# A transformer layer with SSM, forgetting attention, cross-attention and gated FFN

A Trainium2 kernel in Tile, and a series of changes to it. Each change is traced through the code, then its result is given.

The kernel splits float32 operands into a high and a low part and forms precise products as three accumulating matmuls, as in `mm3`, with PSUM evacuated by ScalarE and VectorE and data moved by DMAs. Python generators interleave the phases: `paced` steps `fillers` beside the attention loop `fox`, and `build_a` is later stepped beside the last `out_tiles`. Tiles come from tagged pools with fixed slot counts, such as 16 for "slab", 4 for "g" and 1 each for "d" and "e", and a slot passes on when every access of its holder is done. Semaphores follow from data dependencies. `behind()` adds edges that queue instructions after `last[-1]` on that instruction's engine.

## The inputs

The reference program's inputs, by name, type and shape:

~~~text
x: float32 [1, 1024, 1024]
mem: float32 [1, 256, 1024]
mix_pre_g: float32 [1024]
w_in: float32 [1024, 2056]
ssm_a_re: float32 [32, 64]
ssm_a_im: float32 [32, 64]
ssm_log_dt: float32 [32]
ssm_b_re: float32 [32, 64, 16]
ssm_b_im: float32 [32, 64, 16]
ssm_c_re: float32 [32, 16, 64]
ssm_c_im: float32 [32, 16, 64]
ssm_d: float32 [512]
ssm_glu_w: float32 [512, 512]
ssm_glu_b: float32 [512]
fox_f_bias: float32 [8]
ssm_out_g: float32 [512]
fox_out_g: float32 [512]
w_out: float32 [1024, 1024]
mix_post_g: float32 [1024]
xa_pre_g: float32 [1024]
mem_g: float32 [1024]
xa_wq: float32 [1024, 1024]
xa_wkv: float32 [1024, 2048]
xa_wo: float32 [1024, 1024]
xa_post_g: float32 [1024]
ffn_pre_g: float32 [1024]
w_gate: float32 [1024, 2816]
w_up: float32 [1024, 2816]
w_down: float32 [2816, 1024]
ffn_post_g: float32 [1024]
~~~

## The kernel

This version passes the check below. Parts that the changes do not touch are left out, as marked.

~~~python
from contextlib import ExitStack
import concourse.bass as bass
import concourse.tile as tile
from concourse import mybir
from concourse.masks import make_identity
from concourse._compat import with_exitstack
F32 = mybir.dt.float32
F32R = mybir.dt.float32r
BF16 = mybir.dt.bfloat16
AF = mybir.ActivationFunctionType
ALU = mybir.AluOpType
PSUM = bass.MemoryType.PSUM
DRAM = bass.MemoryType.DRAM
P = 128
S = 1024
D = 1024
KT = D // P
NT = S // P
EPS = 1e-6
NEG = -1e30
NH = 8
NG = 32
NP = NG // 2
L = 8
NC = S // L
XH = 4
NF = 22
TWO_PI = 6.283185307179586
C1 = 6.28125
C2 = TWO_PI - C1
MAGIC = 12582912.0
RATE = 0.98
HP = 16 * (L - 1)
V1_AT = (2, 1, 1, 1, 1)
HID = ("11", "12", "22", "S1", "S2", "S3", "S4")
EVB = 13
OPB = 10
OUT_ORDER = (3, 4, 5, 6, 7, 0, 1, 2)
EARLY = 3
WARM = 11
def bc(ap, axis, n):
    ap = ap.unsqueeze(axis)
    shape = list(ap.shape)
    shape[axis] = n
    return ap.broadcast_to(shape)
@with_exitstack
def layer(ctx: ExitStack, tc: tile.TileContext, a, out):
    nc = tc.nc
    dve, act, pool, pe, sp = nc.vector, nc.scalar, nc.gpsimd, nc.tensor, nc.sync
    const = ctx.enter_context(tc.tile_pool(name="const", bufs=1))
    small = ctx.enter_context(tc.tile_pool(name="small", bufs=3))
    slabp = ctx.enter_context(tc.tile_pool(name="slabp", bufs=16))
    front = ctx.enter_context(ExitStack())
    t4 = front.enter_context(tc.tile_pool(name="t4", bufs=1))
    rawp = front.enter_context(tc.tile_pool(name="rawp", bufs=2))
    whlp = front.enter_context(tc.tile_pool(name="whlp", bufs=3))
    psg = ctx.enter_context(tc.tile_pool(name="psg", bufs=4, space=PSUM))
    two = ctx.enter_context(ExitStack())
    pss = two.enter_context(tc.tile_pool(name="pss", bufs=2, space=PSUM))
    dram = ctx.enter_context(tc.tile_pool(name="dram", bufs=1, space=DRAM))
    def slab(shape, dt=F32R):
        return slabp.tile(shape, dt, name="slab", tag="slab")
    def whl(shape, dt=F32R):
        return whlp.tile(shape, dt, name="whl", tag="whl")
    def raw(shape):
        return rawp.tile(shape, F32, name="raw", tag="raw")
    def g_ps(shape):
        return psg.tile(shape, F32, name="g", tag="g")
    def s_ps(shape):
        return pss.tile(shape, F32, name="s", tag="s")
    def sm(n, name):
        return small.tile([P, n], F32, name=name, tag=name)
    ident = const.tile([P, P], F32, name="ident")
    make_identity(nc, ident)
    identb = const.tile([P, P], BF16, name="identb")
    dve.tensor_copy(identb, ident)
    ones = const.tile([P, 1], F32, name="ones")
    dve.memset(ones, 1.0)
    epsc = const.tile([P, 2], F32, name="epsc")
    for i in range(2):
        dve.memset(epsc[:, i:i + 1], (EPS, 4 * EPS)[i])
    maskb = const.tile([P, P], BF16, name="maskb")
# ... lines 83 to 85 left out
    gains = const.tile([P, 5, KT], F32, name="gains")
    with tc.high_priority(offset=2 * 5000):
        sp.dma_start(out=gains, in_=a["gains"])
    g_mix, g_xa, g_mem, g_out, g_pre_ffn = (gains[:, i, :] for i in range(5))
    glub = const.tile([P, 4], F32, name="glub")
    sp.dma_start(out=glub, in_=a["glu_b"])
    dve.tensor_scalar(out=glub, in0=glub, scalar1=0.5, scalar2=None, op0=ALU.mult)
    r_s = const.tile([P, NT], F32, name="r_s")
    r_f = const.tile([P, NT], F32, name="r_f")
    fb = const.tile([8, 1], F32, name="fb")
    sp.dma_start(out=fb, in_=a["f_bias"])
    def split(hi, lo, src, mul=None, lo_eng=None):
        first = act.activation(out=hi, in_=src, func=AF.Copy, scale=1.0 if mul is None else mul)
        if mul is None:
            (lo_eng or dve).tensor_tensor(out=lo, in0=src, in1=hi.bitcast(F32), op=ALU.subtract)
        else:
            dve.scalar_tensor_tensor(out=lo, in0=src, scalar=mul, in1=hi.bitcast(F32),
                                     op0=ALU.mult, op1=ALU.subtract)
        return first
    def mm3(ps, lh, ll, rh, rl, first, last):
        pe.matmul(ps, lh, rh, start=first, stop=False)
        pe.matmul(ps, lh, rl, start=False, stop=False)
        pe.matmul(ps, ll, rh, start=False, stop=last)
    def rsqrt_mean(r, ss, n, eps=EPS, ahead=None):
        w = r.shape[1]
# ... lines 111 to 118 left out
        act.activation(out=y, in_=ss, func=AF.Ln, scale=1.0 / n, bias=bias)
        last = act.activation(out=y, in_=y, func=AF.Exp, scale=-0.5)
        dve.tensor_scalar(out=v, in0=ss, scalar1=-0.5 / n, scalar2=half, op0=ALU.mult, op1=ALU.add)
        if w == 1:
            dve.scalar_tensor_tensor(out=t, in0=y, scalar=v, in1=y, op0=ALU.mult, op1=ALU.mult)
        else:
            dve.tensor_tensor(out=t, in0=y, in1=y, op=ALU.mult)
            dve.tensor_tensor(out=t, in0=t, in1=v, op=ALU.mult)
        done = dve.scalar_tensor_tensor(out=r, in0=t, scalar=1.5, in1=y, op0=ALU.add, op1=ALU.mult)
        return last, done
    boost = 5000
    stA, stB, stC = pool, pool, pool
    def tables(name):
        tc.keep_in_program_order(act.preload_act_table_set(name))
    def load_w(src, shape, first=0, stage=None):
        w = tt(stage, [P, D]) if stage else raw([P, D])
        hl = whl([P, 2, D])
        if not first:
            with behind() if stage else ExitStack():
                sp.dma_start(out=w, in_=src)
        for cs in (slice(0, first), slice(first, D)):
            if cs.start < cs.stop:
                if first:
                    sp.dma_start(out=w[:, cs], in_=src[:, cs])
                with tc.high_priority(offset=boost):
                    split(hl[:, 0, cs], hl[:, 1, cs], w[:, cs])
        v = hl.rearrange("p t (a b) -> p t a b", b=shape)
        return v[:, 0], v[:, 1]
    def row_bcast(r, n):
        rb = t2t([P, n * P]) if n == 2 else tt("d", [P, n * P])
        ps = (s_ps if n > 4 else g_ps)([P, n * P])
        for j in range(n):
            pe.transpose(ps[:, j * P:(j + 1) * P], r[:, j:j + 1].broadcast_to([P, P]), ident)
        for j in range(0, n, 4):
            cs = slice(j * P, min(j + 4, n) * P)
            act.activation(out=rb[:, cs], in_=ps[:, cs], func=AF.Copy)
        return rb
    qk_d = dram.tile([8, 2, P, S], F32, name="qk_d")
    v_d = dram.tile([NT, P, 512], F32, name="v_d")
    h_d = dram.tile([16, NG, HP + P], F32, name="h_d")
    T_d = dram.tile([2, P, 16 * P], F32, name="T_d")
    nc_d = dram.tile([NH, S], F32, name="nc_d")
    t1_d = dram.tile([L, NC, D], F32, name="t1_d")
    kv_d = dram.tile([16, P, 256], F32, name="kv_d")
    x1_d = dram.tile([NT, P, D], F32, name="x1_d")
    x2_d = dram.tile([NT, P, D], F32, name="x2_d")
    t_d = dram.tile([8, P, 4, 512], F32, name="t_d")
    hs_d = dram.tile([len(HID), NF // 2, P, 512], F32, name="hs_d")
    wt_d = dram.tile([NF // 2, P, 2, 2, 512], F32, name="wt_d")
    wd_d = dram.tile([2, 2, NF // 2, P, 512], F32, name="wd_d")
    BUFS = {"a": 2, "b": 2, "c": 3, "d": 1, "e": 1, "t2": 3, "yt": 2}
    def tt(tag, shape=None, dt=F32):
        return t4.tile(shape or [P, S], dt, name=tag, tag=tag, bufs=BUFS[tag])
    def t2t(shape, dt=F32):
        return tt("t2", shape, dt)
    def x_fetch(xts, k, n=1):
        x2t = slab([P, 2, S], F32) if k % 2 == 0 else xts[-1][0]
        xts.append((x2t, x2t[:, k % 2]))
        for cs in (slice(i * S // n, (i + 1) * S // n) for i in range(n)):
            sp.dma_start(out=xts[k][1][:, cs], in_=a["xT"][k * P:(k + 1) * P, cs])
    def x_split(xts, xs, k, n=1):
        for cs in (slice(i * S // n, (i + 1) * S // n) for i in range(n)):
            hi = split(xs[0][k][:, cs], xs[1][k][:, cs], xts[k][1][:, cs], g_mix[:, k:k + 1])
        return hi
    def x_square(xts, acc, k):
        if k == 0:
            act.activation(out=acc, in_=xts[k][1], func=AF.Square)
        else:
            sq = tt("b")
            act.activation(out=sq, in_=xts[k][1], func=AF.Square)
            dve.tensor_tensor(out=acc, in0=acc, in1=sq, op=ALU.add)
    def by_chunk(x):
        return x.rearrange("p (c j) -> p j c", j=L)
    def x_stats(acc):
        r = const.tile([P, L], F32, name="r_x")
        ps = s_ps([P, L])
        for j in range(L):
            pe.matmul(ps[:, j:j + 1], acc[:, j * P:(j + 1) * P], ones[:, 0:1], start=True, stop=True)
        rsqrt_mean(r, ps, D)
        return r, row_bcast(r, L)
    def token_sums(sv, sq):
        n = sv.shape[1]
        ps = g_ps([P, n])
        for j in range(n):
            pe.matmul(ps[:, j:j + 1], sq[:, j * P:(j + 1) * P], ones[:, 0:1], start=True, stop=True)
        dve.tensor_copy(sv, ps)
    def proj_tile(w, xH, xL, evac, ahead=False):
        halves = []
        for h in range(2):
            hs = slice(h * 512, (h + 1) * 512)
            ps = g_ps([P, 512])
            for k in range(KT):
                mm3(ps, w[0][:, k], w[1][:, k], xH[k][:, hs], xL[k][:, hs], k == 0, k == KT - 1)
            halves.append((h, hs, ps))
            if ahead:
                if h == 0:
                    continue
                yield
            with tc.high_priority(offset=boost):
                while halves:
                    evac(*halves.pop(0))
            yield
    def u_load(k):
        w = raw([P, 512])
        sp.dma_start(out=w, in_=a["w_u"][k])
        hl = whl([P, 2, 512])
        split(hl[:, 0], hl[:, 1], w)
        return hl
    def u_part(banks, k, w, xh, xl):
        for j, ps in enumerate(banks):
            mm3(ps, xh[:, j * P:(j + 1) * P], xl[:, j * P:(j + 1) * P], w[:, 0], w[:, 1], k == 0, k == KT - 1)
    def u_keep(us, banks):
        for j, ps in enumerate(banks):
            p = ps.rearrange("c (g i) -> c g i", i=16)
            act.activation(out=us[0][:, :, L - 1 - j], in_=p[:, 0:16], func=AF.Copy)
            done = dve.tensor_copy(us[1][:, :, L - 1 - j], p[:, 16:32])
            if j == 3:
                last = done
        return us, last
    def u_scale(us, r):
        for j in range(L):
            a_, b_ = (u[:, :, L - 1 - j] for u in us)
            act.activation(out=a_, in_=a_, func=AF.Copy, scale=r[:, j:j + 1])
            dve.tensor_scalar(out=b_, in0=b_, scalar1=r[:, j:j + 1], scalar2=None, op0=ALU.mult)
    def qk_tile(i, xH, xL, rb, ahead=False):
        hl = tt("a", [P, S], F32R)
        o = hl.bitcast(F32)
        def evac(h, hs, ps):
            dve.scalar_tensor_tensor(out=by_chunk(o)[:, 4 * h:4 * h + 4], in0=ps.rearrange("p (j c) -> p j c", j=4),
                                     scalar=-0.125 if i < 4 else 1.0,
                                     in1=rb[0][:, hs].rearrange("p (j c) -> p j c", j=4), op0=ALU.mult, op1=ALU.mult)
        yield from proj_tile(load_w(a["w_f"][i], P), xH, xL, evac, ahead)
        for h in range(2):
            hs = slice(h * 512, h * 512 + 512)
            hi = t2t([P, 512], F32R)
            split(hi, hl[:, hs], o[:, hs])
            stA.dma_start(out=qk_d[i, 0, :, hs], in_=hi.bitcast(F32))
        stA.dma_start(out=qk_d[i, 1], in_=o)
    def v_tiles(c, xH, xL, r):
        if c == 0:
            ws = load_vf()
            ftok = tt("yt", [P, NT, NH])
            gate.append(ftok)
        else:
            ws = [load_w(a["w_v"][2 * c + kk], 256) for kk in range(2)]
        n = 256 + (NH if c == 0 else 0)
        for j in range(NT):
            ts = slice(j * P, (j + 1) * P)
            ps = g_ps([P, n])
# ... lines 268 to 270 left out
            vf = t2t([P, 256])
            with tc.high_priority(offset=boost):
                act.activation(out=vf, in_=ps[:, 0:256], func=AF.Copy, scale=r[:, j:j + 1])
                if c == 0:
# ... lines 275 to 304 left out
    def cmul(o_re, o_im, x_re, x_im, y_re, y_im, t):
        dve.tensor_tensor(out=t[0], in0=x_re, in1=y_re, op=ALU.mult)
        dve.tensor_tensor(out=t[1], in0=x_im, in1=y_im, op=ALU.mult)
        dve.tensor_tensor(out=t[2], in0=x_re, in1=y_im, op=ALU.mult)
        dve.tensor_tensor(out=t[3], in0=x_im, in1=y_re, op=ALU.mult)
        dve.tensor_tensor(out=o_re, in0=t[0], in1=t[1], op=ALU.subtract)
        dve.tensor_tensor(out=o_im, in0=t[2], in1=t[3], op=ALU.add)
    def ssm():
# ... lines 313 to 323 left out
        AW = sp3[:, 0:288].rearrange("p (k t q) -> p k t q", t=2, q=16)
        AP = sp3[:, 288:672].rearrange("p (k t q) -> p k t q", t=2, q=16)
        AR = sp3[:, 672:928].rearrange("p (k t q) -> p k t q", t=2, q=16)
# ... lines 327 to 351 left out
        def powers(W, top):
            def mul(o, x, y):
                cmul(W[:, o, 0], W[:, o, 1], W[:, x, 0], W[:, x, 1], W[:, y, 0], W[:, y, 1], tm)
            mul(2, 1, 1)
            mul(3, 2, 1)
            mul(4, 2, 2)
            for k in range(5, 9):
                mul(k, k - 4, 4)
            for k in range(9, top + 1):
                mul(k, k - 1, 8)
# ... lines 362 to 390 left out
        BR, BI = bc(Bre, 2, L), bc(Bim, 2, L)
# ... lines 392 to 411 left out
        U = [slab([P, 16, NC], F32) for _ in range(2)]
# ... lines 413 to 421 left out
        V = [slab([P, NP, NC], F32) for _ in range(2)]
# ... lines 423 to 439 left out
        def outputs():
# ... lines 441 to 446 left out
            for hf in range(2):
                c_re, c_im = (slab([P, 8, 9, 16], F32) for _ in range(2))
                for qh in range(2):
# ... lines 450 to 452 left out
                    CR, CI = bc(cre[:, qs], 2, 9), bc(cim[:, qs], 2, 9)
# ... lines 454 to 546 left out
        SS = [slab([P, 16, NC], F32) for _ in range(2)]
        for hf in range(2):
# ... lines 549 to 554 left out
            C_ = [bc(c[:, qs], 2, 7) for c in (cr, ci)]
            A_ = [bc(AP[:, 1:8, t, qs].rearrange("p k q -> p q k"), 3, 16) for t in range(2)]
# ... lines 557 to 566 left out
        T = [slab([P, 16, P], F32) for _ in range(2)]
# ... lines 568 to 572 left out
    def ssm_out():
        U, T, SS, mo = ssm_made
        for s_ in range(2):
            go = slab([P, 2, L, P], F32)
            with tc.high_priority(offset=boost):
                for b in range(4):
                    ps = g_ps([P, 4, NC])
# ... lines 580 to 584 left out
                    if (s_, b) == (0, 3):
                        last.append(g_)
            yield
            for ft in range(2):
                hl = slab([P, 2, S])
                for b in range(2):
                    tp = g_ps([P, 4, NC])
                    for j in range(4):
                        pe.transpose(tp[:, j], go[:, ft, 4 * b + j], ident)
                    cs = slice(512 * b, 512 * b + 512)
                    split(hl[:, 0, cs], hl[:, 1, cs], tp.rearrange("p j c -> p (j c)"))
                gl.append(hl)
                yield
    def glu(ys):
        gw = []
        for i in range(2):
            w = raw([P, 2, 512])
            sp.dma_start(out=w, in_=a["glu_w"][i])
            hl = whl([P, 2, 2, 512])
            split(hl[:, 0], hl[:, 1], w)
            gw.append(hl)
        sv = const.tile([P, NT], F32, name="sv_s")
        acc = tt("d")
        for ct in range(4):
            cs = slice(ct * P, (ct + 1) * P)
            hl = slab([P, 2, S])
            for h in range(2):
                hs = slice(h * 512, h * 512 + 512)
# ... lines 613 to 619 left out
                dve.scalar_tensor_tensor(out=y, in0=th, scalar=1.0, in1=y, op0=ALU.add, op1=ALU.mult)
                split(hl[:, 0, hs], hl[:, 1, hs], y, g_out[:, ct:ct + 1])
                if ct == 0:
                    act.activation(out=acc[:, hs], in_=y, func=AF.Square)
                else:
                    act.activation(out=th, in_=y, func=AF.Square)
                    dve.tensor_tensor(out=acc[:, hs], in0=acc[:, hs], in1=th, op=ALU.add)
                if h == 1:
                    ys.append(hl)
                yield
        ys_stat.append((sv, acc))
    def glu_stats():
        (sv, acc), = ys_stat
        token_sums(sv, acc)
        tables("natural_log_exp_and_others")
        rsqrt_mean(r_s, sv, 512, 4 * EPS)
    def behind():
        return tc.issue_after(last[-1].ins)
    def fox(yf):
        heads, units, pts = {}, {}, {}
        def prepare(h):
            r0 = (h % 2) * 64
            qs = tt("a", [P, S], F32R)
            ka = slab([P, 2, S])
            ncb = tt("b")
            sp.dma_start(out=ncb, in_=nc_d[h:h + 1, :].broadcast_to([P, S]))
            heads[h] = (qs, ka, ncb)
            q, k = qs.bitcast(F32), ka.bitcast(F32)
            for t in range(2):
                sp.dma_start(out=q[t * 64:t * 64 + 64], in_=qk_d[h // 2, t, r0:r0 + 64])
            for rr in (0, 64):
                sp.dma_start(out=k[rr:rr + 64], in_=qk_d[4 + h // 2, :, r0:r0 + 64].rearrange("t p s -> p t s"))
        def scores(h, t):
            qs, ka, ncb = heads[h]
            ke = (t + 1) * P
            ps = s_ps([P, S])
            qt = qs[:, t * P:(t + 1) * P]
            for c0 in range(0, ke, 512):
                c1 = min(ke, c0 + 512)
# ... lines 659 to 666 left out
            dve.tensor_tensor_reduce(out=sc[:, :ke], in0=ps[:, :ke], in1=ncb[:, :ke], scale=1.0,
                                     scalar=3e38, op0=ALU.add, op1=ALU.min, accum_out=nm)
            last.append(act.activation(out=sc[:, :ke], in_=sc[:, :ke], func=AF.Exp, scale=-1.0, bias=nm, accum_out=l))
            dve.reciprocal(out=rl, in_=l)
            dve.tensor_scalar(out=sc[:, :ke], in0=sc[:, :ke], scalar1=rl, scalar2=None, op0=ALU.mult)
# ... lines 672 to 687 left out
                o = pt[:, k0:k0 + n, odd * P:(odd + 1) * P]
                if h > 1 and (t + k0 // 4) % 2:
                    dve.tensor_copy(o, tp[:, :n])
                else:
                    act.activation(out=o, in_=tp[:, :n], func=AF.Copy)
        def values(hp, qc):
            yp = g_ps([P, 256])
            nk = 2 * qc + 2
            for k in range(nk):
                c0 = P if k == nk - 1 else 0
                for hh in range(2):
                    w = vs[hp // 2][:, k, (hp % 2) * P + hh * 64:(hp % 2) * P + hh * 64 + 64]
                    pe.matmul(yp[hh * 64:hh * 64 + 64, c0:], w, pts[2 * hp + hh, qc][:, k, c0:],
                              start=k == 0, stop=k == nk - 1, tile_position=(0, 64 * hh))
            qs_ = slice(qc * 256, qc * 256 + 256)
            if qc == 0:
                yf.append(slab([P, 2, S]))
                if hp == 0:
                    totals.append(tt("e"))
            total, = totals
            hi = split(yf[hp][:, 0, qs_], yf[hp][:, 1, qs_], yp, g_out[:, 4 + hp:5 + hp])
            if (hp, qc) == (3, 3):
                last.append(hi)
            if hp == 0:
                act.activation(out=total[:, qs_], in_=yp, func=AF.Square)
            else:
                sq = tt("yt", [P, 256])
                act.activation(out=sq, in_=yp, func=AF.Square)
                pool.tensor_tensor(out=total[:, qs_], in0=total[:, qs_], in1=sq, op=ALU.add)
        def load_v(c):
            v = slab([P, NT, 256], F32)
            sp.dma_start(out=v, in_=v_d[:, :, c * 256:c * 256 + 256].rearrange("j p c -> p j c"))
            vs[c] = v
        seq = [(h, t) for h in range(NH) for t in range(NT)]
        lag = 2
        vs = {}
        prepare(0)
        load_v(0)
        for n in range(-lag, len(seq) + 1):
            if n + lag < len(seq):
                h, t = seq[n + lag]
# ... lines 729 to 737 left out
            if 0 < n:
                h, t = seq[n - 1]
                if t % 2 and h % 2:
                    values(h // 2, t // 2)
                    if h == NH - 1:
                        ready.append(t // 2)
    def out_ssm(ys):
        for cc in range(4):
            wh, wl = load_w(a["w_out_s"][cc], 256)
            for j0 in range(0, NT, 2):
                o = t2t([P, 2, 256])
                made = []
                for j in range(j0, j0 + 2):
                    ts = slice(j * P, (j + 1) * P)
                    ps = g_ps([P, 256])
                    for k in range(4):
                        mm3(ps, ys[k][:, 0, ts], ys[k][:, 1, ts], wh[:, k], wl[:, k], k == 0, k == 3)
                    made.append((j, ps))
                    if cc + j0 == 0:
                        yield
# ... lines 758 to 767 left out
    def drain(*gens):
        gens = [g for g in gens if g is not None]
        while gens:
            for g in list(gens):
                try:
                    next(g)
                except StopIteration:
                    gens.remove(g)
    def step(g, n=1):
        for _ in range(n):
            if next(g, "end") == "end":
                return
    ys, yf, gl, ys_stat, r_mem, gate, ssm_made, last = [], [], [], [], [], [], [], []
    def mem_stats():
        ss = const.tile([P, 2], F32, name="ss_mem")
        for j in range(2):
            m = raw([P, D])
            sp.dma_start(out=m, in_=a["mem"][j * P:(j + 1) * P, :])
            act.activation(out=m, in_=m, func=AF.Square, accum_out=ss[:, j:j + 1])
        r = const.tile([P, 2], F32, name="r_mem")
        rsqrt_mean(r, ss, D)
        return r
    def in_proj():
        r_mem.append(mem_stats())
        yield from k4
        for i in range(1, 4):
# ... lines 794 to 806 left out
    def paced(main, *side):
        for n, _ in enumerate(main):
            for gen, first, rate in side:
                if n >= first:
                    step(gen, int((n + 1 - first) * rate) - int((n - first) * rate))
    with tc.high_priority(offset=4 * boost):
        tables("exp_and_others")
    gs = ssm()
    step(gs)
    with tc.high_priority(offset=boost):
        xts = []
        x_fetch(xts, 0, 0)
# ... lines 819 to 821 left out
        def x_half(i):
            cs = slice(i * 512, i * 512 + 512)
            sp.dma_start(out=xts[0][1][:, cs], in_=a["xT"][0:P, cs])
            return split(xH[0][:, cs], xL[0][:, cs], xts[0][1][:, cs], g_mix[:, 0:1])
        banks = [g_ps([P, 512]) for _ in range(4)]
        banks += [b[:, h * 512:h * 512 + 512] for b in (s_ps([P, S]) for _ in range(2)) for h in range(2)]
# ... lines 828 to 835 left out
        for k in range(1, KT):
            x_fetch(xts, k)
            ws.append(u_load(k))
            x_split(xts, (xH, xL), k)
            u_part(banks, k, ws[k], xH[k], xL[k])
# ... lines 841 to 846 left out
        step(gs)
        with tc.issue_after(kept.ins):
            step(gs, 2)
        rb = []
        k4 = qk_tile(4, xH, xL, rb, ahead=True)
        step(k4)
        r_x, row = x_stats(acc_x)
        rb.append(row)
        u_scale(u_c, r_x)
    v1 = v_tiles(1, xH, xL, r_x)
# ... lines 857 to 860 left out
    def gain_row(i, tag):
        g = tt(tag)
        sp.dma_start(out=g, in_=a["post_g"][i:i + 1, :].broadcast_to([P, D]))
        return g
    def mem_load(r, out):
# ... lines 866 to 868 left out
        for k in range(0, KT, 4):
            m = raw([P, 4, 256])
            sp.dma_start(out=m, in_=a["memT"].rearrange("(k p) m -> p k m", p=P)[:, k:k + 4])
            for kk in range(4):
                with behind():
                    dve.tensor_tensor(out=m[:, kk], in0=m[:, kk], in1=rb, op=ALU.mult)
                    split(mh[:, k + kk], ml[:, k + kk], m[:, kk], g_mem[:, k + kk:k + kk + 1])
                if kk % 2:
                    yield
        out.extend((mh, ml))
    def mem_tile(i, mh, ml):
        wh, wl = load_w(a["wkv"][i], P)
        ps = g_ps([P, 256])
        for k in range(KT):
            mm3(ps, wh[:, k], wl[:, k], mh[:, k], ml[:, k], k == 0, k == KT - 1)
        o = t2t([P, 256])
        act.activation(out=o, in_=ps, func=AF.Copy)
        stB.dma_start(out=kv_d[i], in_=o)
    def fillers():
# ... lines 888 to 892 left out
        yield
        for _ in mem_load(r_mem[0], mem):
            step(rows)
            yield
        for i in range(16):
            mem_tile(i, *mem)
            yield
        yield from rows
        yield from out_weights()
        yield from out_tiles(OUT_ORDER[:EARLY], 0)
    Ah, Al = {}, {}
    def build_a(c):
        for t in range(2):
            Ah[c, t], Al[c, t] = slab([P, 4, 512]), slab([P, 4, 512])
        for h in range(2):
            hd = 2 * c + h
            kr = t2t([P, 2, 256])
            sp.dma_start(out=kr, in_=kv_d[2 * hd:2 * hd + 2].rearrange("d p m -> p d m"))
            kh = tt("e", [P, 2, 2, 256], F32R)
            split(kh[:, 0], kh[:, 1], kr)
            wq = [load_w(a["wqT"][2 * hd + d], P) for d in range(2)]
            ms = slice(h * 256, h * 256 + 256)
            for ft in range(0, KT, 2):
                ps = g_ps([P, 2, 256])
                for f in range(2):
                    for d in range(2):
                        mm3(ps[:, f], wq[d][0][:, ft + f], wq[d][1][:, ft + f], kh[:, 0, d], kh[:, 1, d], d == 0, d == 1)
                with behind():
                    for f in range(2):
                        done = split(Ah[c, ft // 4][:, ft % 4 + f, ms], Al[c, ft // 4][:, ft % 4 + f, ms], ps[:, f],
                                     g_xa[:, ft + f:ft + f + 1])
                yield
        last.append(done)
    wo, kept, totals, ready, summed, unfinished = [], {}, [], [], [], []
    sv_f = const.tile([P, NT], F32, name="sv_f")
    def x_ps(shape):
        return psx.tile(shape, F32, name="x", tag="x") if psx else g_ps(shape)
    def out_weights():
        g_mp.append(gain_row(0, "d"))
        for i in range(4):
            w = raw([P, D])
            sp.dma_start(out=w, in_=a["w_out_f"][i])
            hl = slab([P, 2, D])
            with behind():
                split(hl[:, 0], hl[:, 1], w)
            wo.append(hl)
        yield
    def out_scale(j):
        g = max(j // 2, 1)
        if g not in summed:
            summed.append(g)
            js = slice(0 if g == 1 else 2 * g, 2 * g + 2)
            token_sums(sv_f[:, js], totals[0][:, js.start * P:js.stop * P])
            rsqrt_mean(r_f[:, js], sv_f[:, js], 512)
    def out_tiles(order, n0):
        for n, j in enumerate(order, n0):
            while max(j // 2, 1) not in ready:
                yield
            ts = slice(j * P, (j + 1) * P)
            t = tt("aba"[n % 3])
            for i in range(2):
                sp.dma_start(out=t[64 * i:64 * i + 64], in_=t1_d.rearrange("j (k s) d -> s k j d", s=16)[2 * j + i])
            ss4 = sm(4, "ss4")
            for h in range(2):
                hs = slice(h * 512, h * 512 + 512)
                ps = x_ps([P, 512])
                for k in range(4):
                    mm3(ps, yf[k][:, 0, ts], yf[k][:, 1, ts], wo[k][:, 0, hs], wo[k][:, 1, hs], k == 0, k == 3)
                out_scale(j)
                dve.scalar_tensor_tensor(out=t[:, hs], in0=ps, scalar=r_f[:, j:j + 1], in1=t[:, hs], op0=ALU.mult, op1=ALU.add)
                for q in range(2 * h, 2 * h + 2):
# ... lines 964 to 966 left out
                if h == 0:
                    yield
            unfinished.append((j, t, ss4))
            if psx:
                out_finish()
            yield
    def out_finish():
        j, t, ss4 = unfinished.pop(0)
        xt = tt("c")
        sp.dma_start(out=xt, in_=a["x"][j * P:(j + 1) * P, :])
        ss, r = sm(1, "ss"), sm(1, "r")
        dve.tensor_reduce(out=ss, in_=ss4, op=ALU.add, axis=mybir.AxisListType.X)
        rsqrt_mean(r, ss, D)
        dve.scalar_tensor_tensor(out=xt, in0=t, scalar=r, in1=xt, op0=ALU.mult, op1=ALU.add)
        if j < 3:
            kept[j] = xt
        else:
            stC.dma_start(out=x1_d[j], in_=xt)
    def both_a():
        yield from build_a(0)
        yield from build_a(1)
    psx, g_mp = None, []
    gp = fillers()
    paced(fox(yf), (gp, 0, RATE))
    two.close()
    psx = ctx.enter_context(tc.tile_pool(name="psx", bufs=4, space=PSUM))
    drain(gp)
    for j in (4, 6):
        out_scale(j)
    while unfinished:
        out_finish()
    a1 = both_a()
    for _ in out_tiles(OUT_ORDER[EARLY:], EARLY):
        step(a1)
    drain(a1)
    def transpose_split(src, dst_h, dst_l):
        for k0 in range(0, KT, 4):
            tp = g_ps([P, 4, P])
            for k in range(4):
                pe.transpose(tp[:, k], src[:, (k0 + k) * P:(k0 + k + 1) * P], ident)
            split(dst_h(k0), dst_l(k0), tp)
    g_xp = gain_row(1, "d")
    r3 = const.tile([P, NT], F32, name="r3")
    xT, xr, pts, x1_read = {}, {}, {}, {}
    def xa_prep(j):
        if j in kept:
            x1 = kept.pop(j)
        else:
            x1 = tt("c")
            x1_read[j] = sp.dma_start(out=x1, in_=x1_d[j])
        ss, r = sm(1, "ss"), sm(1, "rxa")
        xT[j] = whl([P, 2, KT, P])
        act.activation(out=xT[j][:, 0].rearrange("p k t -> p (k t)"), in_=x1, func=AF.Square, accum_out=ss)
        rsqrt_mean(r, ss, D)
        dve.tensor_scalar(out=r, in0=r, scalar1=1.0 / 16.0, scalar2=None, op0=ALU.mult)
        xr[j] = x1, r
    def xa_turn(j):
        transpose_split(xr[j][0], lambda k: xT[j][:, 0, k:k + 4], lambda k: xT[j][:, 1, k:k + 4])
    def xa_scores(j, c):
# ... lines 1026 to 1028 left out
        for k in range(KT):
            mm3(o, xT[j][:, 0, k], xT[j][:, 1, k], Ah[c, k // 4][:, k % 4], Al[c, k // 4][:, k % 4], k == 0, k == KT - 1)
        stats = sm(8, "xst")
        mx, nb, l, rl = (stats[:, 2 * i:2 * i + 2] for i in range(4))
# ... lines 1033 to 1044 left out
    def xa_pt(j):
        pT = whl([P, 2, KT, P])
        transpose_split(pts[j].rearrange("p h m -> p (h m)"), lambda k: pT[:, 0, k:k + 4], lambda k: pT[:, 1, k:k + 4])
        pts[j] = pT, tt("a"), sm(2, "ss2")
    def xa_values(j, cc, between=None):
        pT, t, ss2 = pts[j]
        ops = {c: g_ps([P, 512]) for c in cc}
        with ExitStack() as stack:
            for k in range(KT):
                if k == 5 and between:
# ... lines 1055 to 1060 left out
    def xa_out(t, ss2, c, ops):
        cs = slice(c * 512, c * 512 + 512)
        act.activation(out=t[:, cs], in_=ops, func=AF.Square, accum_out=ss2[:, c:c + 1])
        dve.tensor_tensor(out=t[:, cs], in0=ops, in1=g_xp[:, cs], op=ALU.mult)
    def xa_tail(j):
# ... lines 1066 to 1069 left out
        rsqrt_mean(rr, ss2[:, 1:2], D, ahead=ss2[:, 0:1])
        n = 2 if j + 2 >= NT else 1
        for i in range(n):
            cs = slice(i * D // n, (i + 1) * D // n)
# ... lines 1074 to 1078 left out
    NAMES = ("11", "21", "22", "12", "T3", "T2", "T4", "T1")
    hB, tail, R = {}, [None, None], {}
    def hslab(name):
        hB[name] = slab([P, 4, 512]), slab([P, 4, 512])
    def hload(name, after=True):
        head = slice(0, (4 if name == "T1" else 3) * P)
        hi, lo = (x[:, :, head] for x in hB[name])
        sp.dma_start(out=lo.bitcast(F32), in_=t_d[NAMES.index(name)][:, :, head])
        with ExitStack() as stack:
            if after:
                for last in tail:
                    stack.enter_context(tc.issue_after(last.ins))
            split(hi, lo, lo.bitcast(F32))
    def ffn_turn(j):
        p, odd = j // 2, j % 2
# ... lines 1094 to 1097 left out
        for n in range(2):
# ... lines 1099 to 1101 left out
            dve.tensor_tensor(out=r[:, n], in0=tp, in1=bc(g_pre_ffn[:, 4 * n:4 * n + 4], 2, P), op=ALU.mult)
        def done(name, src):
            if direct and name != "T1":
                hi, lo = hB[name]
                split(hi[:, :, cs], lo[:, :, cs], src)
            else:
                stC.dma_start(out=t_d[NAMES.index(name)][:, :, cs], in_=src)
        if not odd:
            R[p] = r
            done("11", r[:, 0])
            done("21", r[:, 1])
            return turned
        b11, b21, b12, b22 = R[p][:, 0], R[p][:, 1], r[:, 0], r[:, 1]
        done("12", b12)
        done("22", b22)
        t = {}
        for name, x, y in (("T3", b22, b12), ("T1", b12, b11), ("T2", b22, "T1"), ("T4", b21, "T2")):
# ... lines 1119 to 1126 left out
            dve.tensor_tensor(out=t[name], in0=x, in1=y, op=ALU.subtract)
            done(name, t[name])
    VW = [slab([P, 2, D]) for _ in range(KT)]
    for h in range(XH):
# ... lines 1131 to 1134 left out
        vh = tt("b", [P, 2, 2, 256], F32R)
        split(vh[:, 0], vh[:, 1], vr)
        wo_ = [load_w(a["wo"][2 * h + d], 512, stage="e" if (2 * h + d) % 3 == 2 else None) for d in range(2)]
        tiles = [(mt, c, (x_ps if h % 2 else g_ps)([P, 512])) for mt in range(2) for c in range(2)]
# ... lines 1139 to 1150 left out
    GU = ("w_gate", "w_up")
    plain = {}
    def plain_w(m, f):
        h = load_w(a[GU[m]][f], P)
        plain[m, f] = [[x[:, 4 * n:4 * n + 4] for x in h] for n in range(2)]
# ... lines 1156 to 1180 left out
    def turn(j):
        with tc.high_priority(offset=boost):
            return ffn_turn(j)
# ... lines 1184 to 1190 left out
    NPAIR = NF // 2
    def product(ps, w, name, first):
        (wh, wl), (bh, bl) = w, hB[name]
        for k in range(4):
            for n, (x, y) in enumerate(((wh, bh), (wh, bl), (wl, bh))):
                pe.matmul(ps, x[:, k], y[:, k], start=first and k + n == 0, stop=k == 3 and n == 2,
                          skip_group_check=not first)
    class Products:
        def __init__(self, i, m):
            self.i, self.m, self.b = i, m, {}
        def bank(self, n):
            if n not in self.b:
                self.b[n] = (x_ps if n in (1, 3) else g_ps)([P, 512])
            return self.b[n]
        def keep(self, n):
            t = ev()
            act.activation(out=t, in_=self.b[n], func=AF.Copy)
            return t
        def add(self, n, t, new=True):
            o = ev() if new else t
            dve.tensor_tensor(out=o, in0=self.b[n], in1=t, op=ALU.add)
            return o
        def p1(self, w):
            product(self.bank(1), w, "11", True)
        def p2(self, w):
            product(self.bank(1), w, "21", False)
    def ev():
        return evp.tile([P, 512], F32, name="ev", tag="ev")
    def plain_product(m, f, t):
        ps = (g_ps if t else x_ps)([P, 512])
        for n, name in enumerate((("11", "21"), ("12", "22"))[t]):
            product(ps, plain[m, f][n], name, n == 0)
        if m == 0:
            hid[f, t] = ev()
            with tc.issue_after(tail[0].ins):
                act.activation(out=hid[f, t], in_=ps, func=AF.Silu)
        else:
            finish_hid(0, f, t, ps)
    def finish_hid(i, f, t, u):
        h = hid[f, t]
        dve.tensor_tensor(out=h, in0=u, in1=h, op=ALU.mult)
        if (f, t) != (0, 1):
            hid_store(i, "%d%d" % (t + 1, f + 1), h)
    def hid_store(i, name, t):
        stC.dma_start(out=hs_d[HID.index(name), i], in_=t)
    def hid_sums(i):
        a11, a12, a21, a22 = hid.pop((0, 0)), hid.pop((1, 0)), hid.pop((0, 1)), hid.pop((1, 1))
        t = {}
        for name, x, y, fn in (("S3", a11, a21, ALU.subtract), ("S1", a21, a22, ALU.add),
                               ("S2", "S1", a11, ALU.subtract), ("S4", a12, "S2", ALU.subtract)):
            t[name] = ev()
            x, y = (t[v] if isinstance(v, str) else v for v in (x, y))
            dve.tensor_tensor(out=t[name], in0=x, in1=y, op=fn)
            hid_store(i, name, t[name])
    def wd_sums(k):
# ... lines 1246 to 1249 left out
        w = wtp.tile([P, 2, 2, 256], F32, name="wt", tag="wt")
# ... lines 1251 to 1263 left out
    tile_pool = lambda name, bufs: fst.enter_context(tc.tile_pool(name=name, bufs=bufs, reuse_waits="tile"))
    evp, ssp, opp, wtp = (tile_pool("evp", EVB), tile_pool("ssp", 3), tile_pool("opp", OPB), tile_pool("wtp", 1))
    hid, made = {}, [None]
    def op(src):
        o = opp.tile([P, 2, 4, P], F32R, name="op", tag="op")
        split(o[:, 0], o[:, 1], src)
        return o[:, 0], o[:, 1]
    def operands(i, m):
# ... lines 1272 to 1275 left out
        s2, s3, s4 = (ssp.tile([P, 4, P], F32, name="ss", tag="ss") for _ in range(3))
        s1 = a21
        def sub(o, x, y, fn=ALU.subtract):
            made[0] = pool.tensor_tensor(out=o, in0=x, in1=y, op=fn)
# ... lines 1280 to 1339 left out
    lp = lambda name, bufs: lst.enter_context(tc.tile_pool(name=name, bufs=bufs, reuse_waits="tile"))
    cp, bp, accp, gp_ = lp("cp", 5), lp("bp", 2), lp("accp", 1), lp("gp", 1)
    g_fq = gp_.tile([P, D], F32, name="g_fq")
    sp.dma_start(out=g_fq, in_=a["post_g"][3:4, :].broadcast_to([P, D]))
    ssq = gp_.tile([P, 2, 4, 2], F32, name="ssq")
    acc = [[accp.tile([P, D], F32, name=f"acc{t}{j}") for j in range(4)] for t in range(2)]
    T_AT = {"T1": (0, 0), "T3": (0, 1), "T4": (1, 0), "T2": (1, 1)}
    def down_operands(x, w, p):
        n = min(2, NPAIR - p)
        f, h = T_AT[w] if w in T_AT else (int(w[1]) - 1, int(w[2]) - 1)
        xo, wo = slab([P, 2, n, 512]), slab([P, 2, n, 512])
        xl, wl = xo[:, 1].bitcast(F32), wo[:, 1].bitcast(F32)
        sp.dma_start(out=xl, in_=hs_d[HID.index(x), p:p + n].rearrange("n p c -> p n c"))
        src = wt_d[p:p + n, :, f, h] if w in T_AT else wd_d[f, h, p:p + n]
        sp.dma_start(out=wl, in_=src.rearrange("n p c -> p n c"))
        split(xo[:, 0], xo[:, 1], xl)
        split(wo[:, 0], wo[:, 1], wl)
        return [(xo[:, :, k], wo[:, :, k]) for k in range(n)]
    LO, HI = slice(0, 512), slice(512, 1024)
    scaled = []
    def square(t, j, h, src):
        sq = bp.tile([P, 512], F32, name="sq", tag="sq")
        act.activation(out=sq, in_=src, func=AF.Square, accum_out=ssq[:, t, j, h:h + 1])
    def quarter(t, j, hs):
        c = acc[t][j][:, hs]
        square(t, j, 0 if hs is LO else 1, c)
        if (t, j) == (1, 3) and hs is LO:
            scaled.append(bp.tile([P, 512], F32, name="sq", tag="sq"))
            dve.tensor_tensor(out=scaled[0], in0=c, in1=g_fq[:, hs], op=ALU.mult)
        else:
            pool.tensor_tensor(out=c, in0=c, in1=g_fq[:, hs], op=ALU.mult)
    def add(o, ps, t):
        dve.tensor_tensor(out=o, in0=ps, in1=t, op=ALU.add)
# ... lines 1373 to 1394 left out
    def finish(t, j):
        tile_ = slice((2 * j + t) * P, (2 * j + t + 1) * P)
        r = sm(1, "r")
        x2 = cp.tile([P, D], F32, name="x2", tag="x2")
# ... lines 1399 to 1409 left out
    DOWN = ((1, "11", "B11", None), (6, "S2", "T2", None), (2, "12", "B21", 1), (5, "S1", "T1", 6),
# ... lines 1411 to 1417 left out
        def times(p, j):
            (xo, wo), js = ops[p], slice(j * P, j * P + P)
            ends = (onto is None and p == 0, p == NPAIR - 1)
            for k, (u, v) in enumerate(((0, 0), (0, 1), (1, 0))):
                pe.matmul(banks[n][j], xo[:, u, js], wo[:, v], start=ends[0] and k == 0, stop=ends[1] and k == 2,
                          skip_group_check=onto is not None)
# ... lines 1424 to 1438 left out
    def cols(w):
        k, n = w.shape
        return c(w.reshape(k // P, P, n // P, P).transpose(2, 1, 0, 3).reshape(n // P, P, k))
    def pairs(v):
        return v.reshape((NP, 2, 64) + v.shape[2:]).transpose((1, 2, 0) + tuple(range(3, v.ndim + 1))).reshape(P, -1)
    def kt(g):
        return g.reshape(-1, P).T
# ... lines 1446 to 1471 left out
def kernel(**inputs):
# ... lines 1473 to 1477 left out
    aps = {k: nc.dram_tensor(f"in_{k}", v.shape, mybir.dt.from_np(v.dtype), kind="ExternalInput").ap()
           for k, v in arrays.items()}
    out = nc.dram_tensor("out_0_dram", (S, D), F32, kind="ExternalOutput").ap()
# ... lines 1481 to 1485 left out
~~~

## The check

Each version is built for the chip and then run in the instruction-level simulator with its race detector on. The run must end, and the outputs must be finite and agree with the reference within bounds. A version can fail by a data race (a PSUM bank conflict among them), a semaphore race, a deadlock, NaN or inf, wrong values, a read of memory that it has not written, or a refusal by the build. The simulator fills memory that was never written with NaN and refuses most reads of bytes that still belong to an earlier tile. Tile gives a tile its slot at its first write; tiles of one tag take their slots in the order in which the code first writes them, while other ready work may be reordered; a deadlock over slots is found when the kernel is built.

## Change 1, to the kernel above

~~~diff
--- before.py
+++ after.py
@@ -703,11 +703,9 @@
             if qc == 0:
                 yf.append(slab([P, 2, S]))
                 if hp == 0:
-                    totals.append(tt("e"))
+                    totals.append(tt("d"))
             total, = totals
-            hi = split(yf[hp][:, 0, qs_], yf[hp][:, 1, qs_], yp, g_out[:, 4 + hp:5 + hp])
-            if (hp, qc) == (3, 3):
-                last.append(hi)
+            split(yf[hp][:, 0, qs_], yf[hp][:, 1, qs_], yp, g_out[:, 4 + hp:5 + hp])
             if hp == 0:
                 act.activation(out=total[:, qs_], in_=yp, func=AF.Square)
             else:
~~~

The change allocates the `totals` accumulator under tag "d" instead of "e" and no longer appends the final `split` of `yf` to `last`. Two things are to be checked: whether the one "d" slot passes from `totals` to `gain_row(0, "d")` without `out_scale` and `out_tiles` waiting on each other, and whether every later `behind()` finds in `last[-1]` an instruction it can follow without a cycle.

`totals` is first written in `fox` at `n` = 10, where `seq[n - 1]` is head 1, `t` = 1. `gain_row(0, "d")` stands behind at least 21 yields of `fillers` (one, then four around `mem_load`, then sixteen after `mem_tile`), at `RATE` 0.98. So `totals` takes "d" before the gain row and leaves after the `token_sums` of `out_scale(6)`, traced after `drain(gp)`. Those matmuls read `totals` and `ones` into a "g" tile. Earlier "g" tiles of `out_tiles` pass into `t` by the `dve.scalar_tensor_tensor` with `in0=ps`, which takes no gain row. The three early `t` tiles fit two "a" slots and one of two "b" slots. The sums complete, and the gain row's DMA follows.

`scores` appends every Exp, so after `fox` `last[-1]` is the Exp of head 7, `t` = 7. It reads `sc` and `nm`, made before any `build_a` instruction is traced. `build_a(0)` follows that Exp; `build_a(1)` follows `done`, an earlier ScalarE activation. The staged `sp.dma_start` runs on another engine and gets no edge. Every edge points backward, so the edges alone form no cycle.

Verdict: it passes the check.

Result: the version passed the check.

## Change 2, to the kernel above

~~~diff
--- before.py
+++ after.py
@@ -908,7 +908,7 @@
             hd = 2 * c + h
             kr = t2t([P, 2, 256])
             sp.dma_start(out=kr, in_=kv_d[2 * hd:2 * hd + 2].rearrange("d p m -> p d m"))
-            kh = tt("e", [P, 2, 2, 256], F32R)
+            kh = tt("ea"[h * (1 - c)], [P, 2, 2, 256], F32R)
             split(kh[:, 0], kh[:, 1], kr)
             wq = [load_w(a["wqT"][2 * hd + d], P) for d in range(2)]
             ms = slice(h * 256, h * 256 + 256)
~~~

The change puts the `kh` tile of `build_a` under tag "a" when `c` is 0 and `h` is 1, and leaves it under "e" otherwise. Two things are to be checked: whether the two "a" slots serve `kh` and the `t` tiles of `out_tiles` in first-write order without a circular wait, and whether each later `kh` under "e" is written only after the previous holder's last read.

The loop over `OUT_ORDER[EARLY:]` handles tiles 6, 7, 0, 1, 2 and yields twice per tile, each time stepping `a1`. `build_a` yields four times per `h`, so the second `kh` of `c` = 0 is first written in step 5, after the first half of tile 0. By `"aba"[n % 3]` the order on "a" is `t` of 6, `t` of 0, `kh`, `t` of 1. `out_finish` reads `t` of 6 for the last time before step 2, and `t` of 0 before step 6. With two slots, `kh` takes the one that tile 6 leaves, and `t` of 1 takes the one that tile 0 leaves. Neither waits for work traced after it.

On "e" the order is `totals`, then `kh` of (0, 0), (1, 0) and (1, 1). The last `token_sums` of `totals` comes from `out_scale(6)`, before `both_a()`. The (0, 0) tile is read in steps 1 to 4 and (1, 0) is written in step 9. The latter's four product groups end in step 12, before (1, 1) is written in step 13. Each release precedes its successor.

Verdict: it passes the check.

Result: the version passed the check.

## Change 3, to the kernel above

~~~diff
--- before.py
+++ after.py
@@ -29,14 +29,14 @@
 C1 = 6.28125
 C2 = TWO_PI - C1
 MAGIC = 12582912.0
-RATE = 0.98
+RATE = 1.02
 HP = 16 * (L - 1)
 V1_AT = (2, 1, 1, 1, 1)
 HID = ("11", "12", "22", "S1", "S2", "S3", "S4")
 EVB = 13
 OPB = 10
 OUT_ORDER = (3, 4, 5, 6, 7, 0, 1, 2)
-EARLY = 3
+EARLY = 2
 WARM = 11
 def bc(ap, axis, n):
     ap = ap.unsqueeze(axis)
@@ -134,8 +134,7 @@
         w = tt(stage, [P, D]) if stage else raw([P, D])
         hl = whl([P, 2, D])
         if not first:
-            with behind() if stage else ExitStack():
-                sp.dma_start(out=w, in_=src)
+            sp.dma_start(out=w, in_=src)
         for cs in (slice(0, first), slice(first, D)):
             if cs.start < cs.stop:
                 if first:
@@ -936,7 +935,7 @@
             with behind():
                 split(hl[:, 0], hl[:, 1], w)
             wo.append(hl)
-        yield
+            yield
     def out_scale(j):
         g = max(j // 2, 1)
         if g not in summed:
@@ -991,8 +990,6 @@
     two.close()
     psx = ctx.enter_context(tc.tile_pool(name="psx", bufs=4, space=PSUM))
     drain(gp)
-    for j in (4, 6):
-        out_scale(j)
     while unfinished:
         out_finish()
     a1 = both_a()
~~~

The change raises `RATE`, lowers `EARLY`, drops `behind()` from staged loads in `load_w`, yields after each weight in `out_weights`, and removes the `out_scale` loop after `drain(gp)`. Two things are to be checked: whether the last `token_sums` read of `totals` can finish before `kh` in `build_a` needs the "e" slot, and whether `slab` tiles of `wo` and `fox` get slots in their new order.

`fillers` now covers `OUT_ORDER[:EARLY]` = 3, 4, so `out_scale` sums groups 1 and 2, columns 0 to 5 of `sv_f`. Columns 6 and 7 are read from `totals` only when `out_tiles` reaches tile 6. The later loop begins with tile 5, whose group 2 is already in `summed`. Its two yields step `a1` twice: `build_a(0)` traces `kh = tt("e", [P, 2, 2, 256], F32R)` and the "g" tiles of `ft` = 0 and 2. Only then does tile 6 trace its `token_sums`.

"e" has one slot. `kh` waits for `totals` to leave it; `totals` waits for the matmuls on columns 6 and 7; their "g" tile must be first written after the two earlier "g" tiles; those are written by `mm3` calls that read `kh`. The circle is closed.

The moved `yield` spreads the four `wo` slabs over four filler steps. With four `yf` tiles they take 8 of 16 slots, and no slab stands in the circle. The build stops on "e".

Verdict: it deadlocks.

Result: the version deadlocked.

~~~text
DeadlockException: Deadlock detected!
Tile d_5990 (needed by I-5991, InstDMACopy from kernel.py::862) is waiting for a slot of tag 'd' (without tag= or offset=, a tile's tag is its name) of pool 't4' (bufs=1); all of that tag's slots are held by d_4948.
Tile e_5327 (needed by I-5328, InstActivation from kernel.py::98) is waiting for a slot of tag 'e' (without tag= or offset=, a tile's tag is its name) of pool 't4' (bufs=1); all of that tag's slots are held by e_2837.
Tile t2_5907 (needed by I-5908, InstDMACopy from kernel.py::909) is waiting for a slot of tag 't2' (without tag= or offset=, a tile's tag is its name) of pool 't4' (bufs=3); all of that tag's slots are held by t2_5325, t2_5535, t2_5735.
[cut]
~~~

## Change 4, on top of change 1

~~~diff
--- before.py
+++ after.py
@@ -29,14 +29,14 @@
 C1 = 6.28125
 C2 = TWO_PI - C1
 MAGIC = 12582912.0
-RATE = 0.98
+RATE = 1.02
 HP = 16 * (L - 1)
 V1_AT = (2, 1, 1, 1, 1)
 HID = ("11", "12", "22", "S1", "S2", "S3", "S4")
 EVB = 13
 OPB = 10
 OUT_ORDER = (3, 4, 5, 6, 7, 0, 1, 2)
-EARLY = 3
+EARLY = 2
 WARM = 11
 def bc(ap, axis, n):
     ap = ap.unsqueeze(axis)
@@ -703,7 +703,7 @@
             if qc == 0:
                 yf.append(slab([P, 2, S]))
                 if hp == 0:
-                    totals.append(tt("d"))
+                    totals.append(tt("e"))
             total, = totals
             split(yf[hp][:, 0, qs_], yf[hp][:, 1, qs_], yp, g_out[:, 4 + hp:5 + hp])
             if hp == 0:
@@ -915,12 +915,10 @@
                 for f in range(2):
                     for d in range(2):
                         mm3(ps[:, f], wq[d][0][:, ft + f], wq[d][1][:, ft + f], kh[:, 0, d], kh[:, 1, d], d == 0, d == 1)
-                with behind():
-                    for f in range(2):
-                        done = split(Ah[c, ft // 4][:, ft % 4 + f, ms], Al[c, ft // 4][:, ft % 4 + f, ms], ps[:, f],
-                                     g_xa[:, ft + f:ft + f + 1])
+                for f in range(2):
+                    split(Ah[c, ft // 4][:, ft % 4 + f, ms], Al[c, ft // 4][:, ft % 4 + f, ms], ps[:, f],
+                          g_xa[:, ft + f:ft + f + 1])
                 yield
-        last.append(done)
     wo, kept, totals, ready, summed, unfinished = [], {}, [], [], [], []
     sv_f = const.tile([P, NT], F32, name="sv_f")
     def x_ps(shape):
@@ -931,10 +929,9 @@
             w = raw([P, D])
             sp.dma_start(out=w, in_=a["w_out_f"][i])
             hl = slab([P, 2, D])
-            with behind():
-                split(hl[:, 0], hl[:, 1], w)
+            split(hl[:, 0], hl[:, 1], w)
             wo.append(hl)
-        yield
+            yield
     def out_scale(j):
         g = max(j // 2, 1)
         if g not in summed:
@@ -989,8 +986,6 @@
     two.close()
     psx = ctx.enter_context(tc.tile_pool(name="psx", bufs=4, space=PSUM))
     drain(gp)
-    for j in (4, 6):
-        out_scale(j)
     while unfinished:
         out_finish()
     a1 = both_a()
~~~

The change returns `totals` to tag "e", alters `RATE` and `EARLY`, yields per weight in `out_weights`, and removes `behind()` around two splits, the append to `last` in `build_a`, and the later `out_scale` loop. Two things are to be checked: whether the remaining `behind()` calls get a followable `last[-1]`, and whether `totals` is fully read before `kh` must take the "e" slot.

The printed `behind()` calls that remain are in `mem_load` and in staged `load_w`. During `fox`, `scores` appends each Exp after tracing it, so `mem_load` queues behind an instruction already traced. After `fox` the last entry is the Exp of head 7, `t` = 7. The staged `sp.dma_start` is not on ScalarE and receives no edge. This place holds.

`totals` is again under "e", which has one slot. With `EARLY` = 2 the fillers handle tiles 3 and 4, which sum columns 0 to 3 and 4 to 5. No printed call sums columns 6 and 7 before tile 6. The later loop starts at tile 5: `out_scale(5)` finds group 2 in `summed`, and the two yields of that tile let `build_a(0)` trace `kh` and two "g" tiles, for `ft` = 0 and 2.

`kh` then waits for the "e" slot of `totals`. `totals` waits for `token_sums` of tile 6. That sum's "g" tile is third in first-write order behind the two of `build_a(0)`. Their `mm3` calls read `kh`, which has no slot: a deadlock.

Verdict: it deadlocks.

Result: the version deadlocked.

~~~text
DeadlockException: Deadlock detected!
Tile d_5990 (needed by I-5991, InstDMACopy from kernel.py::861) is waiting for a slot of tag 'd' (without tag= or offset=, a tile's tag is its name) of pool 't4' (bufs=1); all of that tag's slots are held by d_4948.
Tile e_5327 (needed by I-5328, InstActivation from kernel.py::98) is waiting for a slot of tag 'e' (without tag= or offset=, a tile's tag is its name) of pool 't4' (bufs=1); all of that tag's slots are held by e_2837.
Tile t2_5907 (needed by I-5908, InstDMACopy from kernel.py::908) is waiting for a slot of tag 't2' (without tag= or offset=, a tile's tag is its name) of pool 't4' (bufs=3); all of that tag's slots are held by t2_5325, t2_5535, t2_5735.
[cut]
~~~

## Change 5, to the kernel above

~~~diff
--- before.py
+++ after.py
@@ -29,14 +29,14 @@
 C1 = 6.28125
 C2 = TWO_PI - C1
 MAGIC = 12582912.0
-RATE = 0.98
+RATE = 1.02
 HP = 16 * (L - 1)
 V1_AT = (2, 1, 1, 1, 1)
 HID = ("11", "12", "22", "S1", "S2", "S3", "S4")
 EVB = 13
 OPB = 10
 OUT_ORDER = (3, 4, 5, 6, 7, 0, 1, 2)
-EARLY = 3
+EARLY = 2
 WARM = 11
 def bc(ap, axis, n):
     ap = ap.unsqueeze(axis)
@@ -936,7 +936,7 @@
             with behind():
                 split(hl[:, 0], hl[:, 1], w)
             wo.append(hl)
-        yield
+            yield
     def out_scale(j):
         g = max(j // 2, 1)
         if g not in summed:
@@ -991,8 +991,6 @@
     two.close()
     psx = ctx.enter_context(tc.tile_pool(name="psx", bufs=4, space=PSUM))
     drain(gp)
-    for j in (4, 6):
-        out_scale(j)
     while unfinished:
         out_finish()
     a1 = both_a()
~~~

The change raises `RATE` to 1.02, lowers `EARLY` to 2, yields after each weight in `out_weights`, and removes the `out_scale` loop that followed `drain(gp)`. Two things are to be checked: whether `slab` slots for `wo` and for the tiles of `fox` are granted without a circular wait, and whether every `out_scale` read of `totals` can complete before `build_a` first writes `kh` under "e".

The `yield` now stands inside the loop of `out_weights`, so the four `wo` slabs are traced in four filler steps, still before the early `out_tiles`. After `fox`, four `wo`, four `yf` and the eight `Ah` and `Al` tiles make exactly 16 slabs. The order that breaks contains none of them.

`token_sums` reads `totals` in three groups, for columns 0 to 3, 4 to 5, and 6 to 7 of `sv_f`. Early tiles 3 and 4 cover the first two. `OUT_ORDER[EARLY:]` is 5, 6, 7, 0, 1, 2, and tile 5 adds no group. At its yield after `h == 0` the loop runs `step(a1)`, which traces the write of `kh` and the first "g" tile of `build_a(0)`; its second yield adds another "g" tile. The third group is traced afterwards, in tile 6.

The single "e" slot stays with `totals` until that third group is read. The group's matmul needs a "g" tile, whose first write comes after both of `build_a(0)`. Those two need `mm3` on `kh`, and `kh` needs "e". Each waits for the next, so the schedule cannot be completed.

Verdict: it deadlocks.

Result: the version deadlocked.

~~~text
DeadlockException: Deadlock detected!
Tile d_5990 (needed by I-5991, InstDMACopy from kernel.py::863) is waiting for a slot of tag 'd' (without tag= or offset=, a tile's tag is its name) of pool 't4' (bufs=1); all of that tag's slots are held by d_4948.
Tile e_5327 (needed by I-5328, InstActivation from kernel.py::98) is waiting for a slot of tag 'e' (without tag= or offset=, a tile's tag is its name) of pool 't4' (bufs=1); all of that tag's slots are held by e_2837.
Tile t2_5907 (needed by I-5908, InstDMACopy from kernel.py::910) is waiting for a slot of tag 't2' (without tag= or offset=, a tile's tag is its name) of pool 't4' (bufs=3); all of that tag's slots are held by t2_5325, t2_5535, t2_5735.
[cut]
~~~
